# A change to a kernel

A Trainium2 kernel in raw Bass. Each change is traced through the code before it is run; then its result is given, and at the end why.

## The inputs

From the reference program:

~~~python
D_MODEL = 1024
BATCH = 1
SEQ = 256
DEPTH = 2
CHUNK = 64
Q_BLOCK = 128
HEAD_DIM = 64
N_HEADS_TOTAL = D_MODEL // HEAD_DIM
N_HEADS_B = N_HEADS_TOTAL // 4
N_HEADS_A = (N_HEADS_TOTAL - N_HEADS_B) // 2
N_HEADS_C = N_HEADS_TOTAL - N_HEADS_A - N_HEADS_B
DIFF_QK_DIM = HEAD_DIM // 2
DIFF_V_DIM = HEAD_DIM
WIDTH_A = N_HEADS_A * HEAD_DIM
WIDTH_B = N_HEADS_B * DIFF_V_DIM
WIDTH_C = N_HEADS_C * HEAD_DIM
B_QK_WIDTH = N_HEADS_B * 2 * DIFF_QK_DIM
D_MIX = WIDTH_A + WIDTH_B + WIDTH_C
IN_COLS = 3 * WIDTH_A + 2 * B_QK_WIDTH + WIDTH_B + 3 * WIDTH_C
LEFT_CHUNKS = 8
BAND = (LEFT_CHUNKS + 1) * CHUNK
REL_CLIP = 128
D_FF = 2816
NORM_EPS = 1e-6
NEG_INF = -1e30
FFN_RESIDUAL_WEIGHT = 0.5
MEM_LEN = 256
NSA_HEADS = 8
NSA_GROUPS = 2
NSA_HEAD_DIM = 64
CMP_BLOCK = 32
CMP_STRIDE = 16
CMP_HIDDEN = 4 * NSA_HEAD_DIM
SEL_BLOCK = 64
N_SEL = 16
WINDOW = 512
NSA_QBLOCK = 64
FORCE_SCORE = 1e4
GLA_HEADS = 4
GLA_HEAD_DK = 64
GLA_HEAD_DV = 128
GLA_RANK = 16
GLA_TAU = 16.0
def setup_inputs(seed=0):
    out = dict(first_inputs(seed))
    for name, value in second_inputs(seed + 1).items():
        if name != "x":
            out[name + "_2"] = value
    return out
def setup_inputs(seed=0):
    import zlib
    import numpy as np
    out = dict(_drawn_inputs(seed))
    spreads = {}
    factors = {'diff_lambda_q1': 3.687,
     'diff_lambda_k1': 8.0,
     'mem_2': 2.956,
     'ln_mix_2': 8.0,
     'b_merge_2': 8.0,
     'nsa_q_norm_2': 8.0,
     'nsa_k_norm_2': 8.0,
     'cmp_pe_2': 30.772,
     'gla_b_gate_2': 8.0,
     'gla_norm_2': 8.0,
     'mem_norm_2': 8.0,
     'mem_w_kv_2': 2.824,
     'mem_q_norm_2': 8.0,
     'mem_k_norm_2': 8.0,
     'ln_mlp_2': 5.934}
    for name, (base, spread) in spreads.items():
        noise = np.random.default_rng([zlib.crc32(name.encode()), seed]).standard_normal(out[name].shape)
        drawn = base * np.exp(spread * noise) if base else spread * noise
        out[name] = jnp.asarray(drawn.astype(out[name].dtype))
    for name, factor in factors.items():
        out[name] = (out[name] * factor).astype(out[name].dtype)
    return out
~~~

## The kernel

This version passes the check below. Parts that the changes do not touch are left out, as marked.

~~~python
import math
from collections import Counter
from contextlib import ExitStack
from dataclasses import dataclass
from typing import Any
import numpy as np
import concourse.bass as bass
from concourse import mybir
F32 = mybir.dt.float32
F32R = mybir.dt.float32r
I32 = mybir.dt.int32
ALU = mybir.AluOpType
ACT = mybir.ActivationFunctionType
AX = mybir.AxisListType
P = 128
S = 256
# ... lines 17 to 19 left out
L = 2
EPS = 1e-6
BIG = 1e30
HUGE = 3e38
# ... lines 24 to 31 left out
QKV_A, QKV_B, QKV_C = 768 + 1152, 0, 768
OUT_ORDER = (3, 4, 5, 6, 7, 0, 1, 2)
# ... lines 34 to 39 left out
LEVELS = (128, 64, 32, 16, 8, 4, 2, 1)
SCORE, TURNED, OUT = (4, 5), 6, 7
SEG = ((0, P), (P, S))
BLOCKS = (0, P, 2 * P)
HEAD_COL = {"stick": QKV_C, "band": QKV_A}
NSA_UNITS = 17
Y1_EVENT = {3: 1, 4: 1, 5: 2, 6: 3, 7: 4, 0: 5, 1: 6, 2: 7}
Y2_EVENT = {0: 1, 1: 2, 2: 3, 3: 4, 8: 5, 9: 6, 10: 7, 11: 8, 4: 9, 5: 9, 6: 10, 7: 10}
def mix1_order():
# ... lines 49 to 53 left out
    diff = [("qk", "diff")] + [("unit", "diff", t) for t in range(10)] + [("diff_norm", i) for i in range(3)]
    stick = [("qk", "stick")] + [("unit", "stick", t) for t in range(8)]
    band = [("qk", "band")] + [("unit", "band", t) for t in range(8)]
# ... lines 57 to 65 left out
    ready = lambda: sum(s in order for s in (("diff_norm", 2),)) + sum(
        ("unit", k, t) in order for k in ("stick", "band") for t in (3, 5, 7))
    for i, kt in enumerate(OUT_ORDER[:-4]):
# ... lines 69 to 81 left out
Y2_TILE = {2: 0, 1: 4, 0: 8}
BRANCHES = (2, 0, 1)
ROWS2 = {2: 0, 0: 0, 1: 4}
def mix2_work():
    windows, prep, mem, memory_in, gla, nsa = (
# ... lines 87 to 186 left out
def memory(nc, T, stack):
    def sb(name, shape, dtype=F32):
# ... lines 189 to 192 left out
    return Memory(
# ... lines 194 to 198 left out
        y_hi=sb("y_hi", [P, 12, S], F32R),
        y_lo=sb("y_lo", [P, 12, S], F32R),
        big=sb("big", [P, 12904]),
        memkv=sb("memkv", [P, MT, 1024]),
        soft=sb("soft", [P, 2, 2, 512]),
        qT=sb("qT", [P, 4, S]),
        kT=sb("kT", [P, 4, S]),
# ... lines 206 to 209 left out
        psum=stack.enter_context(nc.psum_tensor("psum", [P, 8, 512], F32)),
    )
class Views:
    def __init__(self, M):
        big, special, extra, consts, small = M.big, M.special, M.extra, M.consts, M.small
        at = [0]
# ... lines 216 to 224 left out
        self.causal = consts[:, 640:896]
# ... lines 226 to 247 left out
        self.z1 = tiles(big[:, 0:6144])
        self.post = [big[:, 6144 + 1024 * i:7168 + 1024 * i] for i in range(3)]
        self.band = big[:, 9216:10752].rearrange("p (h k) -> p h k", h=NA)
# ... lines 251 to 274 left out
        self.zz = tiles(big[:, 2048:2640])
# ... lines 276 to 318 left out
    def qk_jobs(self, kind, M):
# ... lines 320 to 322 left out
        if kind in HEAD_COL:
            col, scale = HEAD_COL[kind], -0.125 if kind == "band" else 0.125
# ... lines 325 to 340 left out
        slot, slot_hi = c % RING, c % RING_HI
# ... lines 342 to 415 left out
def in_mixer(c):
    block, at = divmod(c, PIECES1) if c < L * PIECES1 else divmod(c - L * PIECES1, PIECES2)
# ... lines 418 to 423 left out
        slot, slot_hi = c % RING, c % RING_HI
# ... lines 425 to 430 left out
def pe_program(M, V, sem):
    pe, psum, hi, lo = M.nc.tensor, M.psum, M.hi, M.lo
    h_hi, h_lo, y_hi, y_lo, soft, qT, kT = M.h_hi, M.h_lo, M.y_hi, M.y_lo, M.soft, M.qT, M.kT
    n = Counter()
    free = {0: None, 1: None, "turned": None, "out": None}
    def nxt(name, k=1):
        n[name] += k
        return n[name]
    def wait_free(bank):
        if free[bank]:
            pe.wait_ge(sem[free[bank][0]], free[bank][1])
# ... lines 442 to 445 left out
    def strip_piece(c, j, a_hi, a_lo, bank, feats=None):
        pe.wait_ge(sem["lo"], c + 1)
        slot, slot_hi = c % RING, c % RING_HI
# ... lines 449 to 458 left out
        slot, slot_hi = c % RING, c % RING_HI
# ... lines 460 to 464 left out
    def rows(c, kt, a_hi, a_lo, bank, start, stop=False):
# ... lines 466 to 477 left out
    def last_rows(c, kts, a_hi, a_lo, bank, turn, ylo={}):
# ... lines 479 to 485 left out
    def turned_tile(src, m, pairs, banks, ready, until):
        f = n["feats"]
        for pair in pairs:
            if ready == "x_in":
                pe.wait_ge(sem[f"x_in{m}"], 16)
            elif ready and pair % 2 == 0:
                pe.wait_ge(sem[ready], until + 2 * m + pair // 2 + 1)
            if m:
                pe.wait_ge(sem["xlo"], 8 * f + pair + 1)
# ... lines 495 to 511 left out
        slot, slot_hi = c % RING, c % RING_HI
# ... lines 513 to 539 left out
    def feed_forward(c, strips, gated, n0, turn_next):
# ... lines 541 to 547 left out
        def turn(s):
# ... lines 549 to 556 left out
            t.then_inc(sem["turned"], 1)
        def down(c, s):
            pe.wait_ge(sem["ylo"], s + 1)
            for i in range(kts):
                rows(c + i, (s - n0) % 2 * kts + i, y_hi, y_lo, 4, s == n0 and i == 0)
# ... lines 562 to 576 left out
        last_rows(c, order, y_hi, y_lo, 4, turn_next, {kts: n0 + strips} if gated else {})
        return c + 4
    def turn_qk(kind):
        for i, (src, col, count, _, _) in enumerate(V.qk_jobs(kind, M)):
            slot = i % 2
            wait_free(slot)
            for k in range(count):
                for m in range(MT):
                    t = pe.transpose(psum[:, SCORE[slot], k * S + m * P:k * S + m * P + P],
# ... lines 586 to 627 stand in the diff
            if u == 0:
                pe.wait_ge(sem["z1"], layer + 1)
                wait_free("out")
            for i in range(m + 1):
                t = pe.matmul(psum[:, OUT, (4 * m + h) * 64:(4 * m + h) * 64 + 64], soft[:, slot, 1, i * P:i * P + P],
# ... lines 633 to 647 stand in the diff
            wait_free("turned")
            pe.matmul(psum[:, TURNED, 0:384], V.tri, a, start=True, stop=False, skip_group_check=True)
# ... lines 650 to 663 stand in the diff
                i, j = step[1:]
                if i > 1 and j == 0:
                    pe.wait_ge(sem[f"z{i - 2}"], layer + 1)
                if i:
                    strip_piece(c0 + 4 * i + j, j, h_hi, h_lo, 2 * (i % 2))
            elif what == "qk":
                for i in {"diff": (0,), "stick": (1, 2, 3), "band": (3, 4, 5)}[step[1]]:
                    pe.wait_ge(sem[f"z{i}"], layer + 1)
                turn_qk(step[1])
                turned_qk[step[1]] = n["qk"]
# ... lines 674 to 699 stand in the diff
                pe.wait_ge(sem["ob"], layer + 1)
                wait_free("turned")
                for i in range(2):
# ... lines 703 to 706 left out
                free["turned"] = ("y1lo", nxt("y1lo"))
            elif what == "rows":
                i, kt = step[1:]
# ... lines 710 to 712 left out
                pe.wait_ge(sem["y1lo"], 7 * layer + Y1_EVENT[kt])
                rows(c0 + 24 + i, kt, y_hi, y_lo, 0, i == 0)
            elif what == "half":
                m, i = step[1:]
                kt = OUT_ORDER[-4:][i]
                pe.wait_ge(sem["y1lo"], 7 * layer + Y1_EVENT[kt])
                half_rows(c0 + 24 + KD - 4 + i, m, kt, y_hi, y_lo, 0, i == 3)
# ... lines 720 to 722 left out
    def mix2(layer, c0, turn_next):
# ... lines 724 to 726 left out
        ready_qk = {}
# ... lines 728 to 736 left out
        def mem_score(u):
            slot = u % 2
            pe.wait_ge(sem["qk"], ready_qk["mem"])
# ... lines 740 to 744 left out
            t.then_inc(sem["score"], 1)
            free[slot] = ("mn", nxt("mn", 2))
        def mem_out(u):
            slot = u % 2
            pe.wait_ge(sem["pt"], nxt("pt"))
# ... lines 750 to 757 left out
        def gla_score(hp, u):
            m, part = u // 2, u % 2
            toks = slice(m * P, m * P + P)
# ... lines 761 to 764 left out
            if u == 2:
                wait_free("turned")
                order = [(0, None)] + order + [(1, None)]
            for hh, i in order:
                half = slice(64 * hh, 64 * hh + 64)
                if i is None:
                    if hh:
                        pe.wait_ge(sem["rowtile"], nxt("rowtile"))
                    t = pe.matmul(psum[:, TURNED, hh * P:hh * P + P], V.decays[0][half, 0, 0:P], V.q_buf[half, 0, P:S],
                                  start=True, stop=True, skip_group_check=True)
                    if not hh:
                        t.then_inc(sem["rowtile"], 1)
# ... lines 777 to 782 left out
                t = pe.matmul(psum[:, SCORE[hh], i * P:i * P + P], lhsT, rhs, start=True, stop=True,
                              skip_group_check=True)
            t.then_inc(sem["score"], 1)
# ... lines 786 to 788 left out
        def gla_out(hp, m):
# ... lines 790 to 792 left out
            wait_free("turned")
            for hh in range(2):
# ... lines 795 to 797 left out
                if m:
                    t = pe.matmul(o, V.att_off[hh], V.gv[:, 0, h * P:h * P + P], start=False, stop=True,
                                  skip_group_check=True)
            t.then_inc(sem["go"], 1)
            free["turned"] = ("og", nxt("og"))
        def gla_step(i):
            if i == 0:
# ... lines 805 to 808 left out
                wait_free("turned")
# ... lines 810 to 821 left out
            elif i >= 6:
                pair = i - 6
# ... lines 824 to 827 left out
                for k in range(2):
                    for m in range(MT):
                        col = (2 * pair + k) * P
# ... lines 831 to 834 left out
        def nsa_step(i):
            h4 = V.hid[0].rearrange("p (k e n) -> p k e n", k=2, e=2)
            if i == 0:
                pe.wait_ge(sem["z_cmp"], layer + 1)
                wait_free("turned")
# ... lines 840 to 844 left out
            elif i == 2:
                pe.wait_ge(sem["cdve"], 8 * layer + 3)
                wait_free("turned")
# ... lines 848 to 851 left out
                free["turned"] = ("cdve", 8 * layer + 4)
            elif i == 4:
                pe.wait_ge(sem["cdve"], 8 * layer + 6)
                wait_free("turned")
                wait_free(0)
                pe.transpose(psum[:, TURNED, 64:96], V.kb, V.ident[0:32, 0:32])
                for e in range(2):
                    t = pe.matmul(psum[:, SCORE[0], 0:64], V.hid_rep[:, e, :], V.w2[:, 1, e, :], start=e == 0,
                                  stop=e == 1)
                t.then_inc(sem["cpe"], 1)
                free["turned"] = free[0] = ("cdve", 8 * layer + 7)
            elif i == 6:
                pe.wait_ge(sem["rotated"], layer + 1)
                turn_qk("nsa")
                ready_qk["nsa"] = n["qk"]
        def nsa_score(u):
            if u == 0:
                pe.wait_ge(sem["qk"], ready_qk["nsa"])
                pe.wait_ge(sem["cdve"], 8 * layer + 8)
                wait_free(0)
                for m in range(MT):
                    for j in range(4):
                        t = pe.matmul(psum[:, SCORE[0], m * P + 32 * j:m * P + 32 * j + 32],
                                      qT[:, j, m * P:m * P + P], V.kbd, start=True, stop=True, skip_group_check=True)
# ... lines 876 to 884 stand in the diff
                wait_free("turned")
                for m in range(MT):
                    t = pe.transpose(psum[:, TURNED, m * P:m * P + P], V.pc[:, m * P:m * P + P], V.ident)
# ... lines 888 to 907 stand in the diff
            if what == "strip":
                i, j = step[1:]
                name = names[i]
                if j == 0:
                    evicted(i)
                a_hi, a_lo = (y_hi, y_lo) if name in ("mk", "mv") else (h_hi, h_lo)
# ... lines 914 to 922 left out
            elif what == "cmp":
# ... lines 924 to 929 left out
                for jj in range(4):
                    k = 4 * j + jj
                    t = pe.matmul(psum[32 * jj:32 * jj + 32, OUT, kv * 256:kv * 256 + 256],
# ... lines 933 to 936 left out
            elif what == "take_cmp":
                free["out"] = ("z_cmp", layer + 1)
            elif what == "windows":
# ... lines 940 to 943 left out
                for g in range(2):
                    for m in range(MT):
                        col = ((m * 2 + kv) * 2 + g) * 128
                        t = pe.transpose(psum[:, SCORE[kv], g * S + m * P:g * S + m * P + P],
                                         V.doubled[:, col:col + 128], V.ident)
                t.then_inc(sem["wt"], 1)
                free[kv] = ("wsum", nxt("wsum"))
            elif what == "mem" and step[1] == 8:
# ... lines 952 to 954 left out
                ready_qk["mem"] = n["qk"]
            elif what == "mem" and step[1] == 4:
                pe.wait_ge(sem["mkey"], layer + 1)
                turn_qk("mem_k")
            elif what == "mem_unit":
                t = step[1]
# ... lines 961 to 967 stand in the diff
                gla_step(step[1])
            elif what == "decay" and step[2] == 3:
                n["eb"] += 2
# ... lines 971 to 975 left out
                    gla_score(hp, t)
            elif what == "nsa":
# ... lines 978 to 989 stand in the diff
                    evicted(len(names) + 1)
                    evicted(len(names))
                if b == 0 and i == 0:
                    pe.wait_ge(sem["branch"], 4 * layer + 2)
                if b == 1 and i == 0:
                    for bank in (0, 1, "turned", "out"):
                        wait_free(bank)
                kt = Y2_TILE[b] + i
                pe.wait_ge(sem["y2lo"], 10 * layer + Y2_EVENT[kt])
                rows(piece[step], kt, y_hi, y_lo, ROWS2[b], i == 0, i == 3)
            elif what == "last_branch":
                kt = Y2_TILE[1] + 2
                pe.wait_ge(sem["y2lo"], 10 * layer + Y2_EVENT[kt + 1])
                last_rows(last_c, (kt, kt + 1), y_hi, y_lo, ROWS2[1], None)
# ... lines 1004 to 1031 left out
def act_program(M, V, sem, landed):
    act, psum, T = M.nc.scalar, M.psum, M.T
    y_hi, soft = M.y_hi, M.soft
    n = Counter()
    pturn = {0: None, 1: None}
    def nxt(name, k=1):
        n[name] += k
        return n[name]
# ... lines 1040 to 1050 left out
        slot, slot_hi = c % RING, c % RING_HI
# ... lines 1052 to 1061 left out
    def feature_tile(gain, out_hi, banks, m):
        toks = slice(m * P, m * P + P)
        for pair, bank in enumerate(banks):
            act.wait_ge(sem["xt"], 8 * n["feats"] + 4 * m + pair + 1)
# ... lines 1066 to 1114 left out
    def feed_forward(c, strips, gated, n0, rstd, once=None):
# ... lines 1116 to 1131 left out
        def turn(c, s):
            bank = 4 if s == n0 else 2
            out = y_hi[:, (s - n0) % 2 * kts:(s - n0) % 2 * kts + kts, :]
            act.wait_ge(sem["turned"], s + 1)
# ... lines 1136 to 1163 left out
    def exponentials(slot, segments):
        prob = soft[:, slot, 0, :]
        mn, total = V.stat[slot][0:2]
        for i, (col, width) in enumerate(segments):
            w = slice(col, col + width)
            act.wait_ge(sem["mn"], nxt("mn"))
            t = act.activation(prob[:, w], prob[:, w], ACT.Exp, scale=-1.0, bias=mn[:, i:i + 1],
                               accum_out=total[:, i:i + 1])
        t.then_inc(sem["exp"], 1)
    def high_part(out, src, done, name, scale=1.0):
        act.wait_ge(sem[done[0]], done[1])
        act.activation(out, src, ACT.Copy, scale=scale).then_inc(sem[name], 1)
# ... lines 1176 to 1179 left out
    def mix1(layer, c0, rstd):
        def stick_logs(u):
            slot = u % 2
            a = soft[:, slot, 0, 0:384]
            act.wait_ge(sem["score"], n["score"])
            if pturn[slot]:
                act.wait_ge(sem["pturn"], pturn[slot])
            own(act.activation(a, psum[:, SCORE[slot], 0:384], ACT.Abs))
            own(act.activation(a, a, ACT.Exp, scale=-1.0))
            act.activation(a, a, ACT.Ln, bias=1.0).then_inc(sem["exp"], 1)
        for step in mix1_order():
# ... lines 1191 to 1196 left out
            elif what == "take" and step[1] % 2:
# ... lines 1198 to 1200 left out
                take(V.z1[:, :, i * 512:i * 512 + 512], 2, V.scale, f"z{i}")
            elif what == "qk":
                turn_qk(step[1])
            elif what == "unit":
                kind, t = step[1:]
                units = 8 if kind == "diff" else 6
                if t < units:
                    n["score"] += 1
                    if kind == "stick":
                        stick_logs(t)
# ... lines 1211 to 1226 stand in the diff
                    act.activation(w, w, ACT.Exp).then_inc(sem["w"], 1)
            elif what == "diff_norm" and step[1] == 0:
                rsqrt(V.ob_cells)
            elif what == "diff_norm" and step[1] == 2:
                high_part(flat(y_hi[:, 3:5, :]), psum[:, TURNED, :], ("obt", layer + 1), "y1hi")
            elif what == "rows":
                round_piece(c0 + 24 + step[1] + AHEAD)
            elif what == "half" and step[1:] == (0, 0):
                round_piece(c0 + 24 + KD - 4 + AHEAD)
            elif what == "half" and step[1:] == (0, 3):
                rest = last_rows(c0 + 24 + KD - 4, 4, 0, True)
        return c0 + 24 + KD, rest
    def mix2(layer, c0, rstd):
# ... lines 1240 to 1265 left out
        def gla_step(i):
# ... lines 1267 to 1283 left out
            elif i >= 6:
                pair = i - 6
                kts = slice(4 + 2 * pair, 6 + 2 * pair)
                high_part(flat(y_hi[:, kts, :]), psum[:, SCORE[pair], :], ("gt", nxt("gt")), "y2hi", V.gla_gain)
        for step in mix2_order():
# ... lines 1289 to 1326 left out
            elif what == "mem_unit":
# ... lines 1328 to 1330 left out
                if 0 <= t - 2 < 4:
                    high_part(y_hi[:, Y2_TILE[2] + t - 2, :], psum[:, OUT, 0:S], ("o", nxt("o")), "y2hi")
            elif what == "gla":
                gla_step(step[1])
            elif what == "decay":
                hp, i = step[1:]
                if i in (1, 2):
                    e = V.decays[i - 1]
                    act.wait_ge(sem["diff"], nxt("diff"))
                    own(act.activation(e, e, ACT.Abs))
                    act.activation(e, e, ACT.Exp, scale=-1.0 / 16).then_inc(sem["decay"], 1)
            elif what == "nsa":
# ... lines 1343 to 1352 left out
                elif i == 6:
                    turn_qk("nsa")
            elif what == "nsa_unit":
                t = step[1]
# ... lines 1357 to 1368 stand in the diff
                round_piece(piece[step] + AHEAD)
            elif what == "gate":
                b = step[1]
# ... lines 1372 to 1432 left out
def dve_program(M, V, sem):
    dve, psum, x = M.nc.vector, M.psum, M.x
    y_hi, y_lo, soft = M.y_hi, M.y_lo, M.soft
    n = Counter()
    prob_used = {0: None, 1: None}
    pt_used = {0: None, 1: None}
    def nxt(name, k=1):
        n[name] += k
        return n[name]
    def wait_used(table, slot):
        if table[slot]:
            dve.wait_ge(sem[table[slot][0]], table[slot][1])
# ... lines 1445 to 1455 left out
    def variance(cells, width):
        ss = cells[0]
        dve.tensor_scalar(ss, ss, 1.0 / width, EPS, ALU.mult, ALU.add).then_inc(sem["var"], 1)
# ... lines 1459 to 1461 left out
    def feature_tile(gain, out_hi, out_lo, banks, m):
        toks = slice(m * P, m * P + P)
        for pair, bank in enumerate(banks):
# ... lines 1465 to 1490 left out
    def row_add(bank, m):
# ... lines 1492 to 1495 left out
        for half in range(2):
            w = slice(512 * half, 512 * half + 512)
            dve.scalar_tensor_tensor(x[:, m, w], psum[:, bank + 2 * m + half, :], y, x[:, m, w], ALU.mult,
                                     ALU.add).then_inc(sem["x"], 1)
# ... lines 1500 to 1506 left out
    def add_plain(bank, m, done):
        dve.wait_ge(sem[done[0]], done[1])
        for half in range(2):
            w = slice(512 * half, 512 * half + 512)
            dve.tensor_tensor(x[:, m, w], x[:, m, w], psum[:, bank + 2 * m + half, :], ALU.add).then_inc(sem["x"], 1)
    def feed_forward(c, strips, gated, n0, rstd, gain, once=None):
# ... lines 1513 to 1515 left out
        col = width if gated else 0
        def product(s):
            bank = 2 if s == n0 + 1 else 0
            dve.wait_ge(sem["silu"], s + 1)
            if s:
                dve.wait_ge(sem["turned"], s)
            if s == n0:
                dve.wait_ge(sem["rstd"], rstd)
            for m in range(MT):
                t = dve.scalar_tensor_tensor(prod_s[:, m, :], psum[:, bank + m, col:col + width], V.scale[:, m:m + 1],
                                             act_s[:, m, :], ALU.mult, ALU.mult)
            t.then_inc(sem["prod"], 1)
        def low(s):
            bank = 4 if s == n0 else 2
            kt = slice((s - n0) % 2 * kts, (s - n0) % 2 * kts + kts)
            dve.wait_ge(sem["yhi"], s + 1)
            dve.tensor_tensor(flat(y_lo[:, kt, :]), flat(psum[:, bank:bank + kts // 2, :]), f32(flat(y_hi[:, kt, :])),
# ... lines 1533 to 1543 left out
            return c, add_norm(gain, 4)
        add_plain(4, 0, ("f", f))
        return c, lambda: add_plain(4, 1, ("used", c))
# ... lines 1547 to 1560 stand in the diff
        dve.wait_ge(sem["exp"], nxt("exp"))
        own(dve.reciprocal(inverse[:, 0:len(segments)], total[:, 0:len(segments)]))
        for i, (col, width) in enumerate(segments):
            w = slice(col, col + width)
            t = dve.tensor_scalar(prob[:, w], prob[:, w], inverse[:, i:i + 1], gates[i] if gates else None, ALU.mult,
                                  ALU.mult if gates else ALU.bypass)
        t.then_inc(sem["prob"], 1)
    def take_turned(slot, width):
        dve.wait_ge(sem["pturn"], nxt("pturn"))
        prob_used[slot] = ("pturn", n["pturn"])
        wait_used(pt_used, slot)
        dve.tensor_copy(soft[:, slot, 1, 0:width], psum[:, TURNED, 0:width]).then_inc(sem["pt"], 1)
# ... lines 1573 to 1576 left out
    def mix1(layer, c0, rstd):
# ... lines 1578 to 1580 left out
        def score(kind, u):
            if kind == "stick":
                n["score"] += 1
            elif kind == "diff":
# ... lines 1585 to 1593 stand in the diff
                normalise(slot, SEG, None)
            elif kind == "diff":
                h, m = u // 2, u % 2
                keys = (m + 1) * P
                prob = soft[:, slot, 0, :]
# ... lines 1599 to 1605 left out
                dve.scalar_tensor_tensor(prob[:, 0:keys], prob[:, S:S + keys], V.c_ratio[slot][:, 0:1],
                                         prob[:, 0:keys], ALU.mult, ALU.add).then_inc(sem["prob"], 1)
            else:
                zt, a = psum[:, SCORE[slot], 0:384], soft[:, slot, 0, 0:384]
                dve.wait_ge(sem["exp"], nxt("exp"))
                own(dve.scalar_tensor_tensor(V.lb[slot], zt, 0.0, a, ALU.min, ALU.subtract))
                dve.tensor_tensor(a, V.lb[slot], zt, ALU.subtract).then_inc(sem["lsub"], 1)
                dve.wait_ge(sem["lsub"], nxt("lsub"))
                for col in (0, S):
                    t = dve.tensor_tensor(a[:, col:col + P], a[:, col:col + P], V.strict, ALU.mult)
                t.then_inc(sem["prob"], 1)
        def turn(kind, u):
            slot = u % 2
            if kind != "stick":
                take_turned(slot, (u % 2 + 1) * P if kind == "diff" else 384)
# ... lines 1621 to 1623 left out
            wait_used(pt_used, slot)
            dve.tensor_tensor(soft[:, slot, 1, 0:384], V.lb[slot], psum[:, TURNED, 0:384],
                              ALU.add).then_inc(sem["logw"], 1)
        def late(u):
            w = soft[:, u % 2, 1, 0:384]
            dve.wait_ge(sem["w"], nxt("w"))
# ... lines 1630 to 1640 stand in the diff
                dve.tensor_tensor(o3, psum[:, OUT, :].rearrange("p (g d) -> p g d", d=64),
                                  V.r0.unsqueeze(2).broadcast_to((P, 8, 64)), ALU.mult).then_inc(sem["ob_read"], 1)
                dve.wait_ge(sem["ob_read"], layer + 1)
                own(dve.tensor_tensor(q3, o3, o3, ALU.mult))
                own(dve.tensor_reduce(V.ob_cells[0], q3, AX.X, ALU.add))
# ... lines 1646 to 1651 left out
            else:
                low_part(flat(y_lo[:, 3:5, :]), psum[:, TURNED, :], flat(y_hi[:, 3:5, :]), "y1hi", "y1lo")
        for step in mix1_order():
            what = step[0]
            if what == "take" and step[1] % 2 == 0:
# ... lines 1657 to 1659 left out
                take(V.z1[:, :, i * 512:i * 512 + 512], 0, V.scale, f"z{i}")
# ... lines 1661 to 1663 left out
                    own(dve.tensor_tensor(V.lams[:, 5:6], V.lams[:, 4:5], V.lam_c[:, 0:1], ALU.subtract))
            elif what == "unit":
                kind, t = step[1:]
# ... lines 1667 to 1676 stand in the diff
                    late(t - 1)
            elif what == "diff_norm":
                diff_norm(step[1])
        nxt("f")
        return c0 + 24 + KD, add_norm(V.post[1], 0)
    def rotate(q4, cos, sin, tmps):
# ... lines 1683 to 1688 left out
        return dve.tensor_tensor(x2, tmps[2], tmps[3], ALU.add)
    def mix2(layer, c0, rstd):
# ... lines 1691 to 1743 left out
        def mem_unit(t):
            if t < 4:
                slot, u = t % 2, t
                prob, mn = soft[:, slot, 0, :], V.stat[slot][0]
                dve.wait_ge(sem["score"], nxt("score"))
                wait_used(prob_used, slot)
                dve.wait_ge(sem["rstd"], done["mq"])
                for m in range(MT):
                    w = slice(m * S, m * S + S)
                    dve.tensor_scalar(prob[:, w], psum[:, SCORE[slot], w], V.cells8[2][:, 4 * m + u:4 * m + u + 1],
                                      HUGE, ALU.mult, ALU.min, accum_out=mn[:, m:m + 1]).then_inc(sem["mn"], 1)
            if 0 <= t - 1 < 4:
                take_turned((t - 1) % 2, 512)
            if 0 <= t - 2 < 4:
                u = t - 2
                pt_used[u % 2] = ("o", nxt("o"))
                kt = Y2_TILE[2] + u
# ... lines 1761 to 1763 left out
        def gla_step(i):
# ... lines 1765 to 1791 left out
            elif i >= 6:
                pair = i - 6
                kts = slice(4 + 2 * pair, 6 + 2 * pair)
                dve.wait_ge(sem["y2hi"], nxt("y2hi"))
                dve.scalar_tensor_tensor(flat(y_lo[:, kts, :]), psum[:, SCORE[pair], :], V.gla_gain,
                                         f32(flat(y_hi[:, kts, :])), ALU.mult, ALU.subtract).then_inc(sem["y2lo"], 1)
        def decay(hp, i):
            csum = V.gla_sum
            if i < 2:
                if i == 0:
                    dve.wait_ge(sem["o" if hp == 0 else "go"], n["o" if hp == 0 else "go"])
                for k in range(4):
                    half = LEVELS[4 * i + k]
# ... lines 1805 to 1808 left out
                t.then_inc(sem["diff"], 1)
# ... lines 1810 to 1817 left out
        def gla_unit(hp, t):
# ... lines 1819 to 1822 left out
            if t < 4:
# ... lines 1824 to 1826 left out
                dve.wait_ge(sem["score"], nxt("score"))
# ... lines 1828 to 1833 left out
                if part:
                    dve.tensor_reduce(V.att_flat.rearrange("p (h q) -> p h q", h=2), by_query, AX.X,
                                      ALU.add).then_inc(sem["att"], 1)
                else:
                    own(dve.tensor_reduce(prod[:, :, 4, :], by_query[:, :, :, 0:4], AX.X, ALU.add))
        def nsa_step(i):
# ... lines 1840 to 1873 left out
            elif i == 4:
# ... lines 1875 to 1881 left out
                dve.tensor_scalar(V.gates, V.zz[:, :, 256:280], -80.0, None, ALU.max).then_inc(sem["gclip"], 1)
# ... lines 1883 to 1886 left out
        def cmp_probs():
# ... lines 1888 to 1892 left out
            dve.wait_ge(sem["score"], nxt("score"))
            for m in range(MT):
                t = dve.tensor_tensor(g3(pc, m), g3(psum[:, SCORE[0], :], m), tab(V.cmp_table, m), ALU.add)
# ... lines 1896 to 1899 left out
        def cmp_finish():
# ... lines 1901 to 1909 left out
            own(dve.tensor_reduce(sum16, all3, AX.X, ALU.add))
            own(dve.tensor_scalar(sum16, sum16, 1e-30, None, ALU.max))
            own(dve.reciprocal(inv16, sum16))
            own(dve.tensor_tensor(by_m, by_m, V.gates[:, :, 0:8], ALU.mult))
            dve.tensor_tensor(all3, all3, inv16.unsqueeze(2).broadcast_to((P, 16, 16)),
                              ALU.mult).then_inc(sem["cprob"], 1)
# ... lines 1916 to 1936 stand in the diff
                j, b, g = (t - 1) // 4, (t - 1) // 2 % 2, (t - 1) % 2
                at = (1 + b) * 8 + 2 * j + g
                normalise(t % 2, SEG, [V.gates[:, m, at:at + 1] for m in range(MT)])
        def branch(b, m):
# ... lines 1941 to 1948 left out
            if b == 0:
                dve.tensor_tensor(V.merged[:, m, :], V.merged[:, m, :], g, ALU.add).then_inc(sem["branch"], 1)
                return
            for half in range(2):
                w = slice(512 * half, 512 * half + 512)
                dve.tensor_tensor(V.merged[:, m, w], V.merged[:, m, w], g[:, w], ALU.add).then_inc(sem["merged"], 1)
        for step in mix2_order():
# ... lines 1956 to 1962 left out
            elif what == "take":
                i = step[1]
                name = names[i]
                if name in ("nk", "mv", "z3", "gv"):
# ... lines 1967 to 1976 left out
                    cols = slice(0, 256 if name == "nk" else V.dests[name].shape[2])
                    take(V.dests[name][:, :, cols], 2 * (i % 2), V.m_cells[2] if name == "mv" else V.scale, "z_" + name)
                elif name == "merge":
                    cols = slice(512 * merges, 512 * merges + 512)
# ... lines 1981 to 1986 left out
            elif what == "take_cmp":
                dve.wait_ge(sem["hidden"], layer + 1)
                dve.tensor_copy(V.hid_rows, psum[:, OUT, :]).then_inc(sem["z_cmp"], 1)
# ... lines 1990 to 2045 left out
        elif s in (4, 5):
# ... lines 2047 to 2052 left out
    def tables(layer, s):
# ... lines 2054 to 2097 left out
def build(nc, T):
    with ExitStack() as stack:
        M = memory(nc, T, stack)
        V = Views(M)
        sem = {name: stack.enter_context(nc.semaphore("s_" + name)) for name in SEMAPHORES}
# ... lines 2103 to 2157 left out
def shape_constants():
    p, q = np.arange(P)[:, None], np.arange(P)[None, :]
    keys = np.arange(S)[None, :]
# ... lines 2161 to 2180 left out
    for i, half in enumerate(LEVELS[1:]):
# ... lines 2182 to 2188 left out
def kernel(**inputs):
# ... lines 2190 to 2194 left out
    band = a["rel_bias"][:, :, rel]
    at = np.arange(S)[None, :] - np.arange(P)[:, None] + 127
# ... lines 2197 to 2225 left out
~~~

## The check

Each version is built for the chip and then run in the instruction-level simulator with its race detector on. The run must end, and the outputs must be finite and agree with the reference within bounds. A version can fail by a data race, a semaphore race, a deadlock, NaN or inf, wrong values, a read of memory that it has not written, or a refusal by the build. The simulator fills memory that was never written with NaN and refuses most reads of bytes that still belong to an earlier tile. The race detector takes semaphore waits and drains, with what follows from them, as order. Queue order serves between TensorE's matmuls and transposes, except in the row-tile case below; on another engine it does not order a compute instruction's write after an earlier compute instruction's read, whatever the distance. It also counts as data races, when nothing orders them, two engines on one PSUM bank and 32-partition quadrant, reads included; two matmuls from different row tiles of one tiling mode into one bank and quadrant; and two Pool instructions in which different Q7 cores both read or both write the same 16 partitions, the cores being counted from each operand's start partition. A wait on an engine's compute instruction covers its earlier compute instructions. Most reads of SBUF or PSUM bytes last written under another tensor's name are refused, padding included.

## Change 1, to the kernel above

~~~diff
--- before.py
+++ after.py
@@ -586,42 +586,50 @@
                                      src[:, m, col + k * P:col + k * P + P], V.ident)
             t.then_inc(sem["qkt"], 1)
             free[slot] = ("qk", nxt("qk"))
-    def turn_blocks(slot, cols, last_value):
+    def turn_blocks(slot, cols):
         pe.wait_ge(sem["prob"], nxt("prob"))
         wait_free("turned")
         for i, col in enumerate(cols):
             t = pe.transpose(psum[:, TURNED, i * P:i * P + P], soft[:, slot, 0, col:col + P], V.ident)
         t.then_inc(sem["pturn"], 1)
-        free["turned"] = last_value
-    def causal_out(slot, base, v, col, start, stop):
-        probs = soft[:, slot, 1, :]
-        out = psum[base:base + 64, OUT, col:col + S]
-        pe.matmul(out[:, 0:P], v[:, 0, :], probs[:, 0:P], start=start, stop=stop, skip_group_check=True)
-        pe.matmul(out[:, P:S], v[:, 0, :], probs[:, P:2 * P], start=start, stop=False, skip_group_check=True)
-        t = pe.matmul(out[:, P:S], v[:, 1, :], probs[:, 2 * P:3 * P], start=False, stop=stop, skip_group_check=True)
-        t.then_inc(sem["o"], 1)
-    def causal_score(slot, q, k, ready):
+        free["turned"] = ("pt", nxt("taken"))
+    def causal_outs(first, v, col, start):
+        for i in range(2):
+            pe.wait_ge(sem["pt"], nxt("pt"))
+        for block, toks in ((0, slice(0, P)), (1, slice(P, S)), (2, slice(P, S))):
+            for g in range(2):
+                t = pe.matmul(psum[64 * g:64 * g + 64, OUT, col + toks.start:col + toks.stop], v[g][:, block // 2, :],
+                              soft[:, (first + g) % 2, 1, block * P:block * P + P], start=start and block < 2,
+                              stop=block != 1, skip_group_check=True)
+                if block == 2:
+                    t.then_inc(sem["o"], 1)
+    def pair_of_scores(first, blocks):
+        wait_free(first)
+        wait_free(1 - first)
+        for i, (cols, weights, moving) in enumerate(blocks):
+            for g in range(2):
+                half = slice(64 * g, 64 * g + 64)
+                t = pe.matmul(psum[:, SCORE[(first + g) % 2], cols], weights[half], moving[half], start=True, stop=True)
+                if i == len(blocks) - 1:
+                    t.then_inc(sem["score"], 1)
+    def causal_scores(first, q, k, ready):
         pe.wait_ge(sem["qk"], ready)
-        wait_free(slot)
-        bank = SCORE[slot]
-        pe.matmul(psum[:, bank, 0:P], q[:, 0:P], k[:, 0:P], start=True, stop=True)
-        pe.matmul(psum[:, bank, P:P + S], q[:, P:S], k, start=True, stop=True).then_inc(sem["score"], 1)
-        free[slot] = ("mn", nxt("mn", 2))
+        pair_of_scores(first, ((slice(0, P), q[:, 0:P], k[:, 0:P]), (slice(P, P + S), q[:, P:S], k)))
+        for g in range(2):
+            free[(first + g) % 2] = ("mn", nxt("mn", 2))
     def mix1(layer, c0, turn_next):
         turned_qk = {}
         def diff_score(u):
             h, m, slot = u // 2, u % 2, u % 2
             keys = (m + 1) * P
             pe.wait_ge(sem["qk"], turned_qk["diff"])
-            wait_free(slot)
+            wait_free(0)
             for j in range(2):
                 r = slice(32 * (2 * (h % 2) + j), 32 * (2 * (h % 2) + j) + 32)
-                if j:
-                    pe.wait_ge(sem["rowtile"], nxt("rowtile"))
-                t = pe.matmul(psum[:, SCORE[slot], j * S:j * S + keys], qT[r, h // 2, m * P:m * P + P],
+                t = pe.matmul(psum[:, SCORE[j], 0:keys], qT[r, h // 2, m * P:m * P + P],
                               kT[r, h // 2, 0:keys], start=True, stop=True)
-                t.then_inc(sem["score" if j else "rowtile"], 1)
-            free[slot] = ("mn", nxt("mn", 2))
+            t.then_inc(sem["score"], 1)
+            free[0] = free[1] = ("mn", nxt("mn", 2))
         def diff_out(u):
             h, m, slot = u // 2, u % 2, u % 2
             pe.wait_ge(sem["pt"], nxt("pt"))
@@ -633,15 +641,12 @@
                               V.z1[:, i, QKV_B + 512 + 64 * h:QKV_B + 576 + 64 * h], start=i == 0, stop=i == m,
                               skip_group_check=True)
             t.then_inc(sem["o"], 1)
-        def stick_score(u):
-            half, slot = slice(64 * (u % 2), 64 * (u % 2) + 64), u % 2
-            q, k = qT[half, u // 2, :], kT[half, u // 2, :]
+        def stick_scores(u):
+            q, k = qT[:, u // 2, :], kT[:, u // 2, :]
             pe.wait_ge(sem["qk"], turned_qk["stick"])
-            wait_free(slot)
-            bank = SCORE[slot]
-            pe.matmul(psum[:, bank, 0:S], k[:, 0:P], q, start=True, stop=True)
-            pe.matmul(psum[:, bank, S:384], k[:, P:S], q[:, P:S], start=True, stop=True).then_inc(sem["score"], 1)
-            free[slot] = ("lsub", nxt("lsub"))
+            pair_of_scores(0, ((slice(0, S), k[:, 0:P], q), (slice(S, 384), k[:, P:S], q[:, P:S])))
+            for slot in range(2):
+                free[slot] = ("lsub", nxt("lsub"))
         def stick_turn(u):
             a = soft[:, u % 2, 0, 0:384]
             pe.wait_ge(sem["prob"], nxt("prob"))
@@ -650,14 +655,12 @@
             pe.matmul(psum[:, TURNED, P:S], V.ones, a[:, S:384], start=False, stop=True,
                       skip_group_check=True).then_inc(sem["pturn"], 1)
             free["turned"] = ("logw", nxt("logw"))
-        def head_out(kind, u):
-            pe.wait_ge(sem["pt"], nxt("pt"))
-            if u % 2 == 0:
-                wait_free("out")
-            v = HEAD_COL[kind]
-            causal_out(u % 2, 64 * (u % 2), V.z1[:, :, v + 768 + 64 * u:v + 832 + 64 * u], S * (u // 2 % 2), True, True)
-            if u % 2:
-                free["out"] = ("y1lo", nxt("y1lo"))
+            nxt("taken")
+        def head_outs(kind, u):
+            wait_free("out")
+            at = HEAD_COL[kind] + 768 + 64 * u
+            causal_outs(0, [V.z1[:, :, at + 64 * g:at + 64 * g + 64] for g in range(2)], S * (u // 2 % 2), True)
+            free["out"] = ("y1lo", nxt("y1lo"))
         for step in mix1_order():
             what = step[0]
             if what == "strip":
@@ -674,26 +677,25 @@
             elif what == "unit":
                 kind, t = step[1:]
                 units = 8 if kind == "diff" else 6
-                if t < units:
-                    if kind == "diff":
+                if kind == "diff":
+                    if t < units:
                         diff_score(t)
-                    elif kind == "stick":
-                        stick_score(t)
+                elif t % 2:
+                    if t >= 3:
+                        head_outs(kind, t - 3)
+                elif t < units:
+                    if kind == "stick":
+                        stick_scores(t)
                     else:
-                        half = slice(64 * (t % 2), 64 * (t % 2) + 64)
-                        causal_score(t % 2, qT[half, t // 2, :], kT[half, t // 2, :], turned_qk[kind])
+                        causal_scores(0, qT[:, t // 2, :], kT[:, t // 2, :], turned_qk[kind])
                 if 0 <= t - 1 < units:
                     u = t - 1
                     if kind == "stick":
                         stick_turn(u)
                     else:
-                        turn_blocks(u % 2, [P * i for i in range(u % 2 + 1)] if kind == "diff" else BLOCKS,
-                                    ("pt", n["pt"] + 1 + (u > 0)))
-                if 0 <= t - 2 < units:
-                    if kind == "diff":
-                        diff_out(t - 2)
-                    else:
-                        head_out(kind, t - 2)
+                        turn_blocks(u % 2, [P * i for i in range(u % 2 + 1)] if kind == "diff" else BLOCKS)
+                if kind == "diff" and 0 <= t - 2 < units:
+                    diff_out(t - 2)
             elif what == "diff_norm" and step[1] == 0:
                 free["out"] = ("ob_read", layer + 1)
             elif what == "diff_norm" and step[1] == 2:
@@ -876,9 +878,8 @@
                 t.then_inc(sem["score"], 1)
                 free[0] = ("cmin", layer + 1)
                 return
-            j, b, g = (u - 1) // 4, (u - 1) // 2 % 2, (u - 1) % 2
-            half = slice(64 * g, 64 * g + 64)
-            causal_score(u % 2, qT[half, j, :], kT[half, b, :], ready_qk["nsa"])
+            j, b = (u - 1) // 4, (u - 1) // 2 % 2
+            causal_scores(1, qT[:, j, :], kT[:, b, :], ready_qk["nsa"])
         def nsa_turn(u):
             if u == 0:
                 pe.wait_ge(sem["cprob"], layer + 1)
@@ -888,20 +889,17 @@
                 t.then_inc(sem["cturn"], 1)
                 free["turned"] = ("cpt", layer + 1)
                 return
-            turn_blocks(u % 2, BLOCKS, ("pt", n["pt"] + 1 + (u > 1)))
-        def nsa_out(u):
-            if u == 0:
-                return
-            j, b, g = (u - 1) // 4, (u - 1) // 2 % 2, (u - 1) % 2
+            turn_blocks(u % 2, BLOCKS)
+        def nsa_outs(u):
+            j, b = (u - 1) // 4, (u - 1) // 2 % 2
             col = S * (j % 2)
             wait_free("out")
-            if b == 0 and g == 0:
+            if b == 0:
                 pe.wait_ge(sem["cpt"], layer + 1)
                 pe.matmul(psum[:, OUT, col:col + S], V.vb[:, j * P:j * P + P], V.pct, start=True, stop=False,
                           skip_group_check=True)
-            pe.wait_ge(sem["pt"], nxt("pt"))
-            causal_out(u % 2, 64 * g, V.zz[:, :, b * P + 64 * g:b * P + 64 * g + 64], col, False, True)
-            if b == 1 and g == 1:
+            causal_outs(1, [V.zz[:, :, b * P + 64 * g:b * P + 64 * g + 64] for g in range(2)], col, False)
+            if b:
                 free["out"] = ("y2lo", nxt("y2lo"))
         for step in mix2_order():
             what = step[0]
@@ -961,7 +959,7 @@
                 if t < 4:
                     mem_score(t)
                 if 0 <= t - 1 < 4:
-                    turn_blocks((t - 1) % 2, [0, S, P, S + P], ("pt", n["pt"] + 1 + (t > 1)))
+                    turn_blocks((t - 1) % 2, [0, S, P, S + P])
                 if 0 <= t - 2 < 4:
                     mem_out(t - 2)
             elif what == "gla":
@@ -978,12 +976,12 @@
                 nsa_step(step[1])
             elif what == "nsa_unit":
                 t = step[1]
-                if t < NSA_UNITS:
+                if t == 0 or t % 2 and t < NSA_UNITS:
                     nsa_score(t)
+                if t % 2 == 0 and t >= 4:
+                    nsa_outs(t - 3)
                 if 0 <= t - 1 < NSA_UNITS:
                     nsa_turn(t - 1)
-                if 0 <= t - 2 < NSA_UNITS:
-                    nsa_out(t - 2)
             elif what == "rows":
                 b, i = step[1:]
                 if b == 2 and i == 0:
@@ -1211,16 +1209,17 @@
                     elif kind == "diff":
                         keys = (t % 2 + 1) * P
                         exponentials(t % 2, ((0, keys), (S, keys)))
-                    else:
-                        exponentials(t % 2, SEG)
+                    elif t % 2 == 0:
+                        exponentials(0, SEG)
+                        exponentials(1, SEG)
                 if 0 <= t - 1 < units:
                     pturn[(t - 1) % 2] = nxt("pturn")
-                if 0 <= t - 2 < units:
-                    o, u = nxt("o"), t - 2
-                    if kind != "diff" and u % 2:
-                        kt = (0 if kind == "band" else 5) + u // 2
-                        col = S * (u // 2 % 2)
-                        high_part(y_hi[:, kt, :], psum[:, OUT, col:col + S], ("o", o), "y1hi")
+                if kind == "diff" and 0 <= t - 2 < units:
+                    nxt("o")
+                elif kind != "diff" and t % 2 and t >= 3:
+                    pair = (t - 3) // 2
+                    kt, col = (0 if kind == "band" else 5) + pair, S * (pair % 2)
+                    high_part(y_hi[:, kt, :], psum[:, OUT, col:col + S], ("o", nxt("o", 2)), "y1hi")
                 if kind == "stick" and 0 <= t - 1 < units:
                     w = soft[:, (t - 1) % 2, 1, 0:384]
                     act.wait_ge(sem["logw"], nxt("logw"))
@@ -1357,12 +1356,12 @@
                 if t == 0:
                     act.wait_ge(sem["cshift"], layer + 1)
                     act.activation(V.pc, V.pc, ACT.Exp, scale=-1.0).then_inc(sem["cexp"], 1)
-                elif t < NSA_UNITS:
-                    exponentials(t % 2, SEG)
-                u = t - 2
-                if 1 <= u < NSA_UNITS:
-                    o, j = nxt("o"), (u - 1) // 4
-                    if u % 4 == 0:
+                elif t % 2 and t < NSA_UNITS:
+                    exponentials(1, SEG)
+                    exponentials(0, SEG)
+                if t % 2 == 0 and t >= 4:
+                    o, j = nxt("o", 2), (t - 3) // 4
+                    if t % 4 == 2:
                         col = S * (j % 2)
                         high_part(y_hi[:, Y2_TILE[0] + j, :], psum[:, OUT, col:col + S], ("o", o), "y2hi")
             elif what == "rows":
@@ -1547,14 +1546,14 @@
     def low_part(out, src, high, name_hi, name_lo):
         dve.wait_ge(sem[name_hi], nxt(name_hi))
         dve.tensor_tensor(out, src, f32(high), ALU.subtract).then_inc(sem[name_lo], 1)
-    def minima(slot, tables, segments):
+    def minima(slot, tables, segments, scores=None):
         prob, mn = soft[:, slot, 0, :], V.stat[slot][0]
         dve.wait_ge(sem["score"], nxt("score"))
         wait_used(prob_used, slot)
         for i, ((col, width), table) in enumerate(zip(segments, tables)):
             w = slice(col, col + width)
-            dve.tensor_tensor_reduce(prob[:, w], psum[:, SCORE[slot], w], table, 1.0, HUGE, ALU.add, ALU.min,
-                                     mn[:, i:i + 1]).then_inc(sem["mn"], 1)
+            dve.tensor_tensor_reduce(prob[:, w], scores[i] if scores else psum[:, SCORE[slot], w], table, 1.0, HUGE,
+                                     ALU.add, ALU.min, mn[:, i:i + 1]).then_inc(sem["mn"], 1)
     def normalise(slot, segments, gates):
         prob = soft[:, slot, 0, :]
         total, inverse = V.stat[slot][1:3]
@@ -1585,9 +1584,9 @@
                 h, m = u // 2, u % 2
                 keys = (m + 1) * P
                 table = V.alibi[:, h, (1 - m) * P:(1 - m) * P + keys]
-                minima(u % 2, (table, table), ((0, keys), (S, keys)))
-            else:
-                minima(u % 2, (V.band[:, u, P:S], V.band[:, u, :]), SEG)
+                minima(u % 2, (table, table), ((0, keys), (S, keys)), [psum[:, bank, 0:keys] for bank in SCORE])
+            elif u % 2 == 0:
+                minima(0, (V.band[:, u, P:S], V.band[:, u, :]), SEG)
         def finish(kind, u):
             slot = u % 2
             if kind == "band":
@@ -1630,11 +1629,11 @@
             for col in (0, S):
                 t = dve.tensor_tensor(w[:, col:col + P], w[:, col:col + P], V.strict, ALU.mult)
             t.then_inc(sem["pt"], 1)
-        def out(kind, u):
-            pt_used[u % 2] = ("o", nxt("o"))
-            if kind != "diff" and u % 2:
-                kt, col = (0 if kind == "band" else 5) + u // 2, S * (u // 2 % 2)
-                low_part(y_lo[:, kt, :], psum[:, OUT, col:col + S], y_hi[:, kt, :], "y1hi", "y1lo")
+        def outs(kind, u):
+            for slot in range(2):
+                pt_used[slot] = ("o", nxt("o"))
+            kt, col = (0 if kind == "band" else 5) + u // 2, S * (u // 2 % 2)
+            low_part(y_lo[:, kt, :], psum[:, OUT, col:col + S], y_hi[:, kt, :], "y1hi", "y1lo")
         def diff_norm(i):
             if i == 0:
                 dve.wait_ge(sem["o"], n["o"])
@@ -1667,10 +1666,14 @@
                 units = 8 if kind == "diff" else 6
                 if t < units:
                     score(kind, t)
+                if kind != "diff" and t % 2 and t >= 3:
+                    outs(kind, t - 3)
                 if 0 <= t - 1 < units:
                     turn(kind, t - 1)
-                if 0 <= t - 2 < units:
-                    out(kind, t - 2)
+                if kind == "band" and t % 2 == 0 and t < units:
+                    minima(1, (V.band[:, t + 1, P:S], V.band[:, t + 1, :]), SEG)
+                if kind == "diff" and 0 <= t - 2 < units:
+                    pt_used[t % 2] = ("o", nxt("o"))
                 if t < units:
                     finish(kind, t)
                 if kind == "stick" and 0 <= t - 1 < units:
@@ -1916,21 +1919,23 @@
         def nsa_unit(t):
             if t == 0:
                 cmp_probs()
-            elif t < NSA_UNITS:
-                minima(t % 2, (V.causal[:, P:S], V.causal), SEG)
+            elif t % 2 and t < NSA_UNITS:
+                minima(1, (V.causal[:, P:S], V.causal), SEG)
+            if t % 2 == 0 and t >= 4:
+                for slot in (1, 0):
+                    pt_used[slot] = ("o", nxt("o"))
+                if t % 4 == 2:
+                    j = (t - 3) // 4
+                    col = S * (j % 2)
+                    kt = Y2_TILE[0] + j
+                    low_part(y_lo[:, kt, :], psum[:, OUT, col:col + S], y_hi[:, kt, :], "y2hi", "y2lo")
             if t == 1:
                 dve.wait_ge(sem["cturn"], layer + 1)
                 dve.tensor_copy(V.pct, psum[:, TURNED, 0:S]).then_inc(sem["cpt"], 1)
             elif 1 <= t - 1 < NSA_UNITS:
                 take_turned((t - 1) % 2, 384)
-            u = t - 2
-            if 1 <= u < NSA_UNITS:
-                pt_used[u % 2] = ("o", nxt("o"))
-                if u % 4 == 0:
-                    j = (u - 1) // 4
-                    col = S * (j % 2)
-                    kt = Y2_TILE[0] + j
-                    low_part(y_lo[:, kt, :], psum[:, OUT, col:col + S], y_hi[:, kt, :], "y2hi", "y2lo")
+            if t % 2 and t < NSA_UNITS:
+                minima(0, (V.causal[:, P:S], V.causal), SEG)
             if t == 0:
                 cmp_finish()
             elif t < NSA_UNITS:
~~~

### Trace

1. The hunks, in order.
   - PE helpers: `turn_blocks` takes its release value from a new counter, `taken`. `causal_outs` and `pair_of_scores`/`causal_scores` issue two heads together (banks 4, 5 and 7; `pt`, `o`, `score`, `mn`).
   - `diff_score`: the two halves go to banks 4 and 5, and `rowtile` is dropped.
   - `stick_scores` and `head_outs` work by pairs. The mix1 unit loop scores on even t and outputs on odd t.
   - NSA: pairs start at odd u, with `first` = 1. The mem call loses an argument. The NSA loop outputs on even t.
   - ACT: two `exponentials` per pair, and `o` advances by 2.
   - DVE: `minima` takes a score list, `outs` works by pairs, and the second `minima` follows `turn`. NSA is done likewise.

2. `taken` against `pt`. For diff, turn(u) happens at t=u+1, after outs up to u-2. The old value for u>=1 was base+(u-1)+2 = base+u+1, and for u=0 it was base+1. The new count gives base+u+1 in both cases. Mem follows the same arithmetic. Stick increments `pt` in `late`, once per unit, and `stick_turn` ends with `nxt("taken")`. NSA unit 0 uses `cpt` and touches neither counter. The printed producers match. The opening lines of `gla_out` are left out; DVE's gla increment shown there is `att`.

3. Diff scores. At u=0, j=0 uses rows 0-31 into bank 4 and j=1 uses rows 32-63 into bank 5. Can the row tiles collide? The Trainium skill's PSUM page makes unordered writes from two row tiles of one tiling mode into one bank and quadrant an error; here the banks differ. At u=1 `wait_free(0)` waits `mn` for both minima of u=0, so both banks have been read. `free[1]` is not waited, but it carries the same value. For u=0, `turned_qk["diff"]` covers both qk evictions. The hidden merge of `mix1_order` could place another qk step among the diff units; the printed lists put qk diff before all diff units, and the rest is not visible.

4. Does one `score` increment cover j=0? It sits on the later matmul. The TensorE page states that matmuls complete in program order even when tiles run concurrently, and a wait covers earlier instructions. `rowtile` loses its increment and its wait together, so the count in gla stays balanced at one increment and one wait. DVE reads `[psum[:, bank, 0:keys] for bank in SCORE]` into prob columns 0 and S, as before. Two `mn` per unit still arrive.

5. Pair scores. `first`=0: g=0 rows 0-63 to bank 4, g=1 rows 64-127 to bank 5, then the second block likewise. `first`=1 swaps the banks, each still fed by one row half. Both `wait_free` calls precede any write. The increments come in the order g=0, g=1; DVE's wait for the first slot is met by g=0's last block while PE may still write only the other bank. Operands match the old ones: stick has k as weights and q moving; causal has q[:,0:P] and k[:,0:P], then q[:,P:S] and k into 128:384.

6. Release values. Band at t=0: slot 0 gets mn+2, slot 1 gets mn+4; DVE runs `minima(0)` then `minima(1)`. NSA at t=1: slot 1 gets +2, slot 0 gets +4; DVE runs `minima(1)` then `minima(0)`. ACT's exponentials use the same orders. Stick frees by `lsub`, one each from `finish` at t and t+1.

7. Band waits by hand. DVE t=0: minima 0 and 1, normalise 0. t=1: turn(0), normalise 1 with ACT's second `exp` from t=0. t=2: minima(0), turn(1), then minima(1); `prob_used[1]` is now pturn of unit 1, so the overwrite waits for PE's read. PE t=2 scores wait `mn` from DVE t=0, then turn(1) waits `prob` from DVE t=1. ACT t=2's second exponentials waits DVE's late minima, which needs only PE's turn(1). No cycle. The last pair, 4 and 5, is scored at t=4 and output at t=7.

8. Stick at t=3. PE runs `head_outs(stick,0)`, waiting for both `late` results; late(1) is in DVE t=2. ACT runs logs(3), then `high_part` after o+2, then w for unit 2. DVE runs `outs`, waiting y1hi, then turn(2), whose pturn PE issues after the outs; PE needs `prob` of unit 2 from DVE t=2. All waits point backward. `outs` sets `pt_used[0]`=o+1 and `pt_used[1]`=o+2 before turn(2) writes slot 0.

9. NSA at t=1. `nsa_score(1)` waits `cmin` and the older release of bank 5. PE then does turn(0), waiting `cprob` from DVE t=0. DVE: minima(1), copy of `V.pct` after `cturn`, minima(0), normalise 1. Does minima(0) endanger V.pc's readers? It writes `soft` and `V.stat`, not `V.pc`. t=3: minima(1), take_turned(2), which sets `prob_used[0]`, then minima(0). t=4: PE outs(1) waits pt of units 1 and 2, taken at DVE t=2 and t=3; DVE sets slot 1 to o+1 and slot 0 to o+2, matching PE's g order. Last: scores 15 and 16 at t=15, unit 16 turned at t=17, outs(15) at t=18.

10. Statistics on one engine. Slot 0's `inverse` is read by normalise at t=2 and rewritten at t=4. Between them minima(0) at t=3 raises `mn`, ACT waits it, and DVE waits ACT's `exp`. That chain orders the rewrite after the earlier read. `total` is covered by the same chain; slot 1 and band have the same shape.

11. Output accumulation. For g=0 and g=1 the outputs are different 64-partition halves, so different quadrants of bank 7. In mix1, block 0 starts columns 0:128 and block 1 starts 128:256. The second `first_mm` clears bits for the finished block 0, not data; block 2 then adds onto block 1's set bits. The other column half keeps its data and was already read through `y1lo`. In NSA the `vb` matmul starts all 256 columns on all partitions, and every causal block has start False, for b=0 and b=1. `v[g][:, block // 2, :]` gives 0,0,1, as before.

12. Output consumers. NSA outs at t=6,10,14,18 have t%4==2, giving j=0,1,2,3; columns 0,256,0,256 agree on all engines. ACT waits after adding 2 each even t. `high_part` reads bank 7, then DVE waits y2hi, then PE waits y2lo before the next j. Mix1 outs at t=3,5,7 match the steps that `ready` looks for, so the Y1 events stand.

13. Semaphore totals per phase are unchanged: diff 1 `score` per unit, stick and band 6 each, NSA 1+16. In mix1 ACT adds one per unit, and DVE either waits or counts one each. `o` remains one per unit, except NSA unit 0.

14. Nothing found fails. The riskiest access is the early overwrite of slot 0's probabilities at odd NSA steps, closed by `take_turned` running before `minima(0)` and `wait_used(prob_used, slot)`. What remains open is hidden: the exact merge order and possible other uses of `pt`. The forecast is a pass.

Verdict before the run: it passes the check (chance of passing: 87 in 100).

### Result

The version passed the check. It also gave the right result on a Trainium2 chip.

## Why change 1 passed

A near version failed with a data race:

~~~text
RaceCondition: Single-core race (core 0)
WRITE(soft) without proper synchronization with prior op READ(soft) which is PE instruction #1330, but this WRITE is only synchronized with PE instructions through #1329.
Prior Instruction I-4725 :  PE Matmult wait:S[s_pt]>=15 out=[dt.float32@psum_set+3072:[[4096, 128], [1, 128]]] in=[dt.float32@consts_set:[[1024, 128], [1, 128]], dt.float32@soft_set+1024:[[2048, 128], [1, 128]]] start_tensor_calc=True stop_tensor_calc=True is_transpose=True tile_size=(128, 128) tile_position=(0, 0) 
[cut]
~~~

From that version to this one:

~~~diff
--- before.py
+++ after.py
@@ -1587,6 +1587,5 @@
                 minima(u % 2, (table, table), ((0, keys), (S, keys)), [psum[:, bank, 0:keys] for bank in SCORE])
             elif u % 2 == 0:
-                for i in range(2):
-                    minima(i, (V.band[:, u + i, P:S], V.band[:, u + i, :]), SEG)
+                minima(0, (V.band[:, u, P:S], V.band[:, u, :]), SEG)
         def finish(kind, u):
             slot = u % 2
@@ -1672,4 +1671,6 @@
                 if 0 <= t - 1 < units:
                     turn(kind, t - 1)
+                if kind == "band" and t % 2 == 0 and t < units:
+                    minima(1, (V.band[:, t + 1, P:S], V.band[:, t + 1, :]), SEG)
                 if kind == "diff" and 0 <= t - 2 < units:
                     pt_used[t % 2] = ("o", nxt("o"))
@@ -1921,5 +1922,4 @@
             elif t % 2 and t < NSA_UNITS:
                 minima(1, (V.causal[:, P:S], V.causal), SEG)
-                minima(0, (V.causal[:, P:S], V.causal), SEG)
             if t % 2 == 0 and t >= 4:
                 for slot in (1, 0):
@@ -1935,4 +1935,6 @@
             elif 1 <= t - 1 < NSA_UNITS:
                 take_turned((t - 1) % 2, 384)
+            if t % 2 and t < NSA_UNITS:
+                minima(0, (V.causal[:, P:S], V.causal), SEG)
             if t == 0:
                 cmp_finish()
~~~

The change scores two heads in one burst, so DVE could refill a probability slot while PE still has to transpose the previous unit from it. `minima` guards that write with `wait_used(prob_used, slot)`, and this protects only if the entry already names the latest reader. `take_turned` sets it: `prob_used[slot] = ("pturn", n["pturn"])`.

For band at t=2, `minima(1)` writes unit 3 into slot 1, whose unit 1 is transposed by PE in that same step. Here it stands after `turn(kind, t - 1)`, so it waits for unit 1's `pturn`. At odd NSA steps from t=3 on, `minima(0)` likewise follows `take_turned`.

The near version ran both minima before the turn, with a stale entry. Its message names a WRITE(soft) not ordered after PE #1330, a transpose reading `soft_set+1024`. With `soft` as [P, 2, 2, 512], that is slot 1's probabilities, first block. Its wait `s_pt>=15` fits band unit 1 if 8 diff and 6 stick units come first. The writer's line is cut, so band's second minima at t=2 is likely, not named. The NSA form of the fault is not run separately.

The rule, a write after another engine's read needs a wait, comes from the message and the check's text.

The trace in hindsight. The forecast was right. Step 7 decided it: `prob_used[1]` is "now pturn of unit 1", so the overwrite waits for PE's read. Step 9 does the same for slot 0 in NSA. Step 14 named the NSA overwrite as the riskiest, while the near message points to slot 1, likely in band, which step 7 had covered.

The result settles for this version the doubts left by hidden lines: the merge order of `mix1_order` behind steps 3 and 12, and other uses of `pt` behind steps 2 and 14. Step 3's "both qk evictions" of the diff job also rested on left-out lines.

To carry over. When work on two double-buffer slots is batched, check that each slot's refill comes after the code that records the slot's latest reader in the wait table; a wait on a stale entry does not protect the read still to come.
